# A change to a kernel

A Trainium2 kernel in raw Bass. Each change is traced through the code before it is run; then its result is given, and at the end why.

## The inputs

From the reference program:

~~~python
D_MODEL = 1024
BATCH = 1
SEQ = 256
DEPTH = 1
MEM_LEN = 256
POOL_WINDOWS = (2, 4, 8, 16)
POOL_GROUPS = 4
POOL_GROUP_DIM = D_MODEL // 8
POOL_DIM = POOL_GROUPS * POOL_GROUP_DIM
MLA_HEADS = 8
QK_NOPE_DIM = 128
QK_ROPE_DIM = 64
V_HEAD_DIM = 128
Q_LORA_RANK = 384
KV_LORA_RANK = 256
MLA_V_DIM = MLA_HEADS * V_HEAD_DIM
ROPE_THETA = 10000.0
Q_BLOCK = 128
XATTN_HEADS = 4
XATTN_HEAD_DIM = 128
XATTN_DIM = XATTN_HEADS * XATTN_HEAD_DIM
N_BRANCHES = 3
IN_SPLIT_SIZES = (POOL_DIM, Q_LORA_RANK, KV_LORA_RANK, QK_ROPE_DIM, XATTN_DIM, N_BRANCHES * D_MODEL)
D_IN = sum(IN_SPLIT_SIZES)
N_GROUPS = 4
EXPERTS_PER_GROUP = 8
N_EXPERTS = N_GROUPS * EXPERTS_PER_GROUP
TOP_K = 2
D_EXPERT = D_MODEL // 4
MOE_BLOCK = 128
RMS_EPS = 1e-6
NEG_INF = -1e30
N_HEADS = 16
HEAD_DIM = D_MODEL // N_HEADS
N_MIXERS = 2
CHUNK = 64
LEFT_CHUNKS = 8
BAND = (LEFT_CHUNKS + 1) * CHUNK
REL_CLIP = 128
N_REL = (CHUNK - 1) + REL_CLIP + 1
N_A_LAYERS = (DEPTH + N_MIXERS - 1) // N_MIXERS
def setup_inputs(seed=0):
    out = dict(first_inputs(seed))
    for name, value in second_inputs(seed + 1).items():
        if name != "x":
            out[name + "_2"] = value
    return out
def setup_inputs(seed=0):
    import zlib
    import numpy as np
    out = dict(_drawn_inputs(seed))
    spreads = {}
    factors = {'gate_b': 3.337,
     'mem_norm_g': 2.777,
     'b_router_group': 8.0,
     'b_router_expert': 2.71,
     'g_post_mix_2': 3.501,
     'g_pre_ffn_2': 3.595,
     'g_post_ffn_2': 4.84}
    for name, (base, spread) in spreads.items():
        noise = np.random.default_rng([zlib.crc32(name.encode()), seed]).standard_normal(out[name].shape)
        drawn = base * np.exp(spread * noise) if base else spread * noise
        out[name] = __import__('jax').numpy.asarray(drawn.astype(out[name].dtype))
    for name, factor in factors.items():
        out[name] = (out[name] * factor).astype(out[name].dtype)
    return out
~~~

## The kernel

This version passes the check below. Parts that the changes do not touch are left out, as marked.

~~~python
from contextlib import ExitStack
import numpy as np
import concourse.bass as bass
from concourse import mybir
F = mybir.dt.float32
FR = mybir.dt.float32r
I32 = mybir.dt.int32
ALU = mybir.AluOpType
# ... lines 9 to 16 stand in the diff
FILL_M = 2
FILL_B = (2, 1, 2, 1, 2, 1, 2, 1)
TILE_AT = {7: 0, 8: 1, 10: 2, 12: 3, 14: 4, 15: 5, 18: 6}
WARM = (24, 16, 32, 18)
# ... lines 21 to 52 left out
class Points:
# ... lines 54 to 58 left out
    def up(self, name, *key):
        if name not in self.sems:
            self.sems[name] = self.semaphore("p_" + name.replace(" ", "_"))
        n = self.count[name] = self.count.get(name, 0) + 1
        assert self.real or (name, key) not in self.value, (name, key)
        self.value[name, key] = n
        self.latest = (self.sems[name], n)
        return self.sems[name], 1
    def at(self, name, *key):
        return (self.sems[name], self.value[name, key]) if self.real else (None, 1)
    def own(self):
        return self.latest
class Counting:
# ... lines 72 to 74 left out
    wait_ge = then_inc = matmul = transpose = copy = activation = tensor_copy = tensor_tensor = nothing
# ... lines 76 to 79 left out
        self.unit, self.first, self.rows, self.k0, self.last = unit, first, rows, k0, last
class Weights:
    def __init__(self):
        self.units, self.pieces, self.run, self.raws, self.key, self.total = [], [], {}, {}, {}, {}
        self.dense_end = self.expert_end = None
    def split(self, key, *srcs):
        self.run[key], k0 = [], 0
        self.total[key] = sum(s.shape[1] for s in srcs)
        for src in srcs:
            k, n = src.shape[1], int(np.prod(src.shape[2:]))
            per = max(1, 1024 // n)
            for a in range(0, k, per):
                rows = min(per, k - a)
                self.run[key].append(len(self.pieces))
                self.pieces.append(Piece(len(self.units), a, rows, k0, k0 + rows == self.total[key]))
                k0 += rows
            self.units.append((src, (k, n), True))
    def whole(self, key, src):
        self.raws[key], self.key[len(self.units)] = len(self.units), key
# ... lines 99 to 110 stand in the diff
            self.before.append(ring[n][1] if n < len(ring) else u - len(ring))
        left = [u for u in range(self.expert_end - len(ring), self.expert_end) if self.slot[u] < RAW]
        for u in range(self.expert_end, len(self.units)):
            n = u - self.expert_end
            self.before.append(left[n] if n < RAW else u - RAW)
            self.slot.append(self.slot[self.before[u]])
        times = {}
        for z, (src, _, _) in zip(self.slot, self.units):
# ... lines 119 to 123 left out
def weights(w_in, w_uq, w_uk, w_uv, pool_w, w_mem_kv, w_br_pool, w_br_mla, w_br_mem, w_out, w_gate_e, w_up_e,
            w_down_e, w_qkv, w_o, w_gate, w_up, w_down, cst_pool):
    wt = Weights()
    def rows4(w, c0, c1):
        v = w.rearrange("(k p) n -> p k n", p=P)[:, :, c0:c1]
        return [v[:, a:min(a + 4, v.shape[1])] for a in range(0, v.shape[1], 4)]
# ... lines 130 to 134 left out
    wt.split("pool", *rows4(w_in[0], 0, 512))
    uq = w_uq[0].rearrange("(k p) (h c) -> p k h c", p=P, h=8)
    wt.split("uqr", uq[:, :, :, 128:192])
    wt.whole("poolc", cst_pool.rearrange("p (k n) -> p k n", k=8))
    wt.whole("poolw", pool_w[0].rearrange("g c d -> c g d"))
    for a in range(2):
        wt.split(("uqn", a), uq[:, :, 4 * a:4 * a + 4, 0:128])
# ... lines 142 to 152 stand in the diff
    for g in range(8):
        for key, w in (("eg", w_gate_e), ("eu", w_up_e), ("ed", w_down_e)):
            for n in range(4 * g, 4 * g + 4):
                wt.whole((key, n), w[0, n].rearrange("(p k) n -> p k n", p=P))
    wt.expert_end = len(wt.units)
    for c in (0, 2, 4, 1, 3, 5):
        wt.split(("qkv", c), *rows4(w_qkv[0], 512 * c, 512 * c + 512))
# ... lines 160 to 167 left out
    after = wt.pieces[wt.run["uv", 1][0]].unit
    wt.plan({wt.raws["poolc"]: after, wt.raws["poolw"]: after})
    return wt
def whole(steps):
    for _ in steps:
        pass
def beside(main, fill, n):
    for _ in main:
        for _ in range(n):
# ... lines 177 to 185 left out
def program(nc, ctx, x, mem, positions, gate_b, gvec, grow, w_route, b_route, rel_ext, cst, out, wt,
            w_gate_e, w_up_e, w_down_e, force_general):
    def sb(name, shape, dt=F):
        return ctx.enter_context(nc.sbuf_tensor(name, shape, dt))
    def sem(name):
        return ctx.enter_context(nc.semaphore(name))
    points = Points(sem)
    up, at, own = points.up, points.at, points.own
    bank = [ctx.enter_context(nc.psum_tensor(f"ps{i}", [P, 512], F)) for i in range(8)]
    raw = sb("raw", [P, RAW, 2048])
    with ExitStack() as rounded:
        wh, wl, fra, frb = (rounded.enter_context(nc.sbuf_tensor(n, s, FR)) for n, s in (
            ("wh", [P, PIECES, 1024]), ("wl", [P, PIECES, 1024]), ("fra", [P, 8192]), ("frb", [P, 4096])))
    ext = sb("ext", [P, EXT, 2048])
# ... lines 200 to 206 stand in the diff
    X = sb("X", [P, 2, 1024])
    H = sb("H", [P, 2, 1024])
    junk = sb("junk", [P, 1024])
    C = sb("C", [P, C_END])
    G = sb("G", [P, G_END])
    st = sb("st", [P, 96])
    big = sb("big", [P, 9984])
# ... lines 214 to 216 left out
    gb = sb("gb", [P, 2, 1024])
    rt = sb("rt", [P, 640])
    flag = sb("flag", [P, 1], I32)
    S = [S3[:, i, :] for i in range(3)]
# ... lines 221 to 226 left out
    def rms(name):
        k = st[:, RMS[name]:RMS[name] + 8]
        return k[:, 0:4], k[:, 4:8]
# ... lines 230 to 242 left out
    lat = big[:, 5888:6656].rearrange("p (i n) -> p i n", i=2)
    kr = big[:, 6656:6912].rearrange("p (i n) -> p i n", i=2)
    lat2 = big[:, 6912:7424].rearrange("p (i n) -> p i n", i=2)
    square_ = big[:, 7424:7936]
    fr = [big[:, a:a + 64].rearrange("p (i c) -> p i c", i=2) for a in (8000, 8064)]
    L3 = [big[:, 8448 + 512 * z:8960 + 512 * z] for z in range(3)]
    merged = big[:, 0:2048].rearrange("p (i n) -> p i n", i=2)
# ... lines 250 to 265 stand in the diff
    qT = big[:, 4096:6144].rearrange("p (t n) -> p t n", t=8)
    kT = big[:, 6144:8192].rearrange("p (t n) -> p t n", t=8)
    ah = [frb[:, 512 * z:512 * z + 512].rearrange("p (k n) -> p k n", k=2) for z in range(2)]
    al = [frb[:, 1024 + 512 * z:1536 + 512 * z].rearrange("p (k n) -> p k n", k=2) for z in range(2)]
# ... lines 270 to 277 left out
    AG = junk[:, 0:512].rearrange("p (k n) -> p k n", k=2)
    WC = S[0][:, 0:64].rearrange("p (i n) -> p i n", i=2)
    WD = S[0][:, 64:128].rearrange("p (i n) -> p i n", i=2)
# ... lines 281 to 287 stand in the diff
        n = wt.units[p.unit][1][1]
        return [t[:, q % PIECES, 0:p.rows * n].rearrange("p (k n) -> p k n", k=p.rows) for t in (wh, wl)]
# ... lines 290 to 296 stand in the diff
        if wt.units[u][2]:
            return at("wl", wt.final[u])
        key = wt.key[u]
        return at("taken", key[0], key[1] // 4) if key[0] in ("eg", "eu", "ed") else at("taken", key)
    s_load = {n: sem("s_" + n) for n in ("mem0", "mem1", "gvec", "cst", "x0", "x1", "pos", "gate0", "gate1", "gffn",
                                         "gfin", "wr", "br", "pm", "pf", "bias", "out")}
    def have(name, n=1):
        return s_load[name], 16 * n
    last = {key: run[-1] for key, run in wt.run.items()}
    LATE = wt.dense_pieces
    branches = [(br, c) for br in (0, 2, 1) for c in range(2)]
    f_go, f_w, f_t, f_h, f_g, f_s, f_a, f_y, f_end, f_done = (
        sem(n) for n in ("f_go", "f_w", "f_t", "f_h", "f_g", "f_s", "f_a", "f_y", "f_end", "f_done"))
# ... lines 310 to 316 left out
    def sync(e, real):
        def fetch(u):
            if wt.before[u] is not None:
                e.wait_ge(*released(wt.before[u]))
            src, dst = wt.units[u][0], slot_view(u)
            if len(src.shape) == 4:
                for a in range(src.shape[1]):
                    e.dma_start(dst[:, a, :].rearrange("p (b c) -> p b c", b=src.shape[2]), src[:, a]).then_inc(
                        s_slot[wt.slot[u]], 16)
            else:
                e.dma_start(dst, src).then_inc(s_slot[wt.slot[u]], 16)
        def load(name, dst, src):
            e.dma_start(dst, src).then_inc(s_load[name], 16)
        def gate_bias(n):
            br, c = branches[n]
            if n == 0:
                e.wait_ge(*mixed_at(3))
            elif n > 1:
                e.wait_ge(*at("biased", n - 2, 1))
# ... lines 336 to 338 left out
            load(f"gate{n % 2}", gbt[n % 2], gate_b[0, br:br + 1, 512 * c:512 * c + 512].to_broadcast([P, 512]))
        mv, xs, ov = (v.rearrange("a (i p) n -> p (a i) n", p=P) for v in (mem, x, out))
        for i in range(2):
# ... lines 342 to 368 stand in the diff
        flag_value = e.value_load(flag[0:1, 0:1], min_val=0, max_val=256)
        if real:
            with e.If(flag_value > limit):
                general_sync(e)
        for u in range(wt.expert_end, wt.expert_end + RAW):
            fetch(u)
# ... lines 375 to 384 left out
    def general_sync(e):
        e.wait_ge(*at("MO", 1, 1))
# ... lines 387 to 394 left out
    def tensor(e, real):
# ... lines 396 to 405 left out
        def turn(name, src, nt, banks, ready, freed="lo", only=None):
# ... lines 407 to 422 left out
        def tokens(key, d, y, freed, ready=(), later=()):
            yh, yl = y
            cols = wt.units[wt.pieces[wt.run[key][0]].unit][1][1]
            for q in wt.run[key]:
                p = wt.pieces[q]
                h, l = halves(q)
                for point in ready if p.k0 == 0 else later if p.k0 == 4 else ():
                    e.wait_ge(*point)
                e.wait_ge(*at("wl", q))
                if p.k0 == 0:
                    enter(2 * d, *freed, 0)
                order = [(kk, i) for kk in range(p.rows) for i in range(2)]
                for kk, i in sorted(order, key=lambda s: s[1]) if p.last else order:
                    if (p.k0 + kk, i) == (0, 1):
                        enter(2 * d + 1, *freed, 1)
                    k, sl = p.k0 + kk, slice(P * i, P * i + P)
                    t = two_term(bank[2 * d + i][:, 0:cols], ((yh[:, k, sl], h[:, kk]), (yl[:, k, sl], h[:, kk]),
                                                              (yh[:, k, sl], l[:, kk])), k == 0, k == wt.total[key] - 1)
                    if p.last and (kk, i) == (p.rows - 1, 0):
                        t.then_inc(*up("piece", q, 0))
                t.then_inc(*up("piece", q))
                yield
        def features(key, b0, y, freed, ready=(), later=()):
            yh, yl = y
            m = wt.units[wt.pieces[wt.run[key][0]].unit][1][1] // P
            for q in wt.run[key]:
# ... lines 449 to 461 left out
                t.then_inc(*up("piece", q))
# ... lines 463 to 479 left out
        e.wait_ge(*have("cst"))
# ... lines 481 to 539 left out
        def pooling():
            yield from tokens("pool", 1, hT, ("kept", "u"))
            for g in range(5):
# ... lines 543 to 552 left out
                if g:
                    yield
                    h = g - 1
                    enter(6 + h % 2, "mixed kept", h)
                    e.wait_ge(*at("kept", "pT", h))
                    if h == 0:
                        e.wait_ge(*landed(wt.raws["poolw"]))
# ... lines 560 to 575 stand in the diff
                e.wait_ge(*at("kept", "v", 1, 1))
                e.wait_ge(*at("kr"))
            for i in range(2):
                o, sl, n = causal_parts(bank[b])[i], slice(P * i, P * i + P), P * (i + 1)
# ... lines 580 to 590 left out
        causal = (0, 128, 256)
        mid = middle()
        mixed_ = mixed()
        beside(attention("x", 4, x_scores, (0, 256, 128, 384), x_values), mixed_, FILL_X)
# ... lines 595 to 603 stand in the diff
        out0 = tokens(("out", 0), 1, mo, ("x1", 0), [at("lo", "merged", 0, 1)], [at("lo", "merged", 4, 1)])
        for _ in range(2):
            next(out0)
        turn("merged", merged, 8, (6, 7), [[at("merged", 5, 1)], []], only=(4,))
        whole(out0)
        out1 = tokens(("out", 1), 0, mo, ("x1", 1))
# ... lines 610 to 637 left out
        def gather(g):
            z = g % 2
            e.wait_ge(*at("sel", g))
# ... lines 641 to 650 left out
        def gather_weights(g):
            enter(1, "CM", g)
            e.wait_ge(*at("sel weights", g))
            for i in range(2):
                t = e.transpose(bank[1][:, P * i:P * i + P], sel[g % 2][:, 256 + P * i:384 + P * i], ident)
            t.then_inc(*up("CM turned", g))
        def experts(g):
            enter(0, "expert a", g)
            for half_, key in enumerate(("eg", "eu")):
                for n in range(4):
                    e.wait_ge(*landed(wt.raws[key, 4 * g + n]))
                for kk in range(8):
                    if half_ == 0 and kk % 4 == 0:
                        e.wait_ge(*at(("XE act", "XE dve")[kk // 4], g))
# ... lines 665 to 687 left out
        def combine(g):
            for c in range(2):
                e.wait_ge(*at(("YE act", "YE dve")[c], g))
# ... lines 691 to 733 left out
        def r_values(h):
# ... lines 735 to 739 left out
            causal_values(bank[6 + b][o:o + 64, 0:256], H[:, 0, 64 * h:64 * h + 64],
                          H[:, 1, 64 * h:64 * h + 64], PT[h % 2]).then_inc(*up("values", "r", h))
        def wide(q, acc, freed, y, first, final, ready):
            h, l = halves(q)
            e.wait_ge(*ready)
# ... lines 745 to 762 left out
        for step, _ in enumerate(attention("r", 16, r_scores, causal, r_values)):
# ... lines 764 to 811 left out
    def scalar(e, real):
        split, limit_q = [0], [LATE]
        def split_to(n):
            while split[0] <= min(n, limit_q[0] - 1):
                q = split[0]
                p = wt.pieces[q]
                if p.first == 0:
                    e.wait_ge(*landed(p.unit))
                if q == LATE:
                    e.wait_ge(*at("combined", 1, 1))
                if q >= PIECES:
                    e.wait_ge(*at("piece", q - PIECES))
                e.copy(halves(q)[0], piece_view(q)).then_inc(*up("wh", q))
                split[0] += 1
        def stream(key):
            for q in wt.run[key]:
                split_to(q + AHEAD)
                yield
        def square(acc, part, scratch, *point):
            e.activation(scratch[:, 0:part.shape[-1]], part, ACT.Square, accum_out=acc).then_inc(*up("squared", *point))
        def keep(dst, b, key, *point):
            e.wait_ge(*key)
            e.copy(dst, b).then_inc(*up("kept", *point))
        def two(b):
            return bank[b][:, :].rearrange("p (j n) -> p j n", j=2)
        def high(name, dst, nt, banks, gcol, only=None):
            n = 0
            for a in range(0, nt, 4) if only is None else only:
                for i in range(2):
# ... lines 841 to 850 left out
                    t.then_inc(*up("hi", name, a, i))
        def attention(name, heads, width, exps, finish):
            for step in range(heads + 3):
                if 0 <= step - 2 < heads:
                    h = step - 2
                    e.wait_ge(*at("turned", name, h))
                    e.copy(PT[h % 2][:, 0:width], bank[5][:, 0:width]).then_inc(*up("PT", name, h))
# ... lines 858 to 875 left out
        def finish(name, dst):
            def take(h):
                e.wait_ge(*at("values", name, h))
                e.copy(dst[:, h, :], bank[6 + h % 2][:, 0:256]).then_inc(*up("out hi", name, h))
            return take
        e.wait_ge(*have("mem0"))
        square(rms("mem")[0][:, 0:1], H[:, 0, :], junk, "mem", 0)
        e.wait_ge(*have("gvec"))
# ... lines 884 to 886 left out
        e.wait_ge(*have("x0"))
# ... lines 888 to 900 left out
        def latents():
            yield from stream("qd")
            for i in range(2):
                e.wait_ge(*(at("piece", last["qd"], 0) if i == 0 else at("piece", last["qd"])))
# ... lines 905 to 911 left out
            for i in range(2):
                e.wait_ge(*at("piece", last["kvd"]))
# ... lines 914 to 918 left out
            for i in range(2):
                for j in range(2):
                    t = e.activation(ck[0][:, j, P * i:P * i + P], bank[6][:, 256 * i + P * j:256 * i + P * j + P], ACT.Copy,
                                     scale=G[:, G_KV + j:G_KV + j + 1])
                t.then_inc(*up("hi", "lat2", 0, i))
            yield True
            yield from stream("uqr")
            for i in range(2):
                yield True
                e.wait_ge(*at("qr turned", i))
                e.copy(qrT[:, :, P * i:P * i + P], bank[6 + i][:, :].rearrange("p (j n) -> p j n", j=4)).then_inc(
# ... lines 930 to 945 left out
        def pooling():
            yield from stream("pool")
            for i in range(2):
                keep(uu[:, i, :], bank[2 + i][:, :], at("piece", last["pool"]), "u", i)
            for g in range(5):
                if g < 4:
                    keep(pT[:, g, :], bank[4 + g % 2][:, 0:256], pooled(g), "pT", g)
                if g:
# ... lines 954 to 970 stand in the diff
        beside(attention("x", 4, 512, x_exps, finish("x", ym[0])), mixed_, FILL_X)
# ... lines 972 to 980 stand in the diff
        out0 = stream(("out", 0))
        for _ in range(2):
            next(out0)
        high("merged", mo[0], 8, (6, 7), None, only=(4,))
        whole(out0)
        out1 = stream(("out", 1))
# ... lines 987 to 996 left out
        for i in range(2):
            v = H[:, 0, :] if i == 0 else H[:, 1, :].rearrange("p (k c) -> p k c", k=8)[:, :, 0:64]
            e.activation(v, v, ACT.Copy, scale=rms("h2")[1][:, i:i + 1]).then_inc(*up("h2", i))
# ... lines 1000 to 1006 left out
        def gather(g):
            e.wait_ge(*at("gathered", g, 0))
            e.copy(XE[g % 2][:, 0:4, :], bank[2][:, :].rearrange("p (j n) -> p j n", j=4)).then_inc(*up("XE act", g))
        gather(0)
        for g in range(8):
# ... lines 1012 to 1017 left out
            e.wait_ge(*at("CM turned", g))
            e.copy(CM[z], bank[1][:, 0:256]).then_inc(*up("CM", g))
# ... lines 1020 to 1022 left out
            e.copy(AT[z], bank[1][:, 0:256]).then_inc(*up("AT", g))
            e.wait_ge(*at("down", g))
            e.copy(YE[0], bank[2][:, :]).then_inc(*up("YE act", g))
        if real:
            with e.If(flag_value > limit):
                general_scalar(e)
        limit_q[0] = len(wt.pieces)
        e.wait_ge(*at("MO", 0, 1))
        square(rms("fin")[0][:, 0:1], MO[:, 0, :], junk, "fin", 0)
        split_to(LATE)
        for i in range(2):
            e.wait_ge(*at("block 1", i))
            e.wait_ge(*(at("squared", "fin", 0) if i == 0 else at("squared", "pre", 0)))
            square(rms("pre")[0][:, i:i + 1], X[:, i, :], junk, "pre", i)
        high("pre", hT[0], 8, (4, 5, 6, 7), G_MIX2)
        def qk(c, d):
            yield from stream(("qkv", c))
# ... lines 1040 to 1050 left out
        def r_finish(h):
            if h % 2:
                k = h // 2
                e.wait_ge(*at("values", "r", h))
                e.copy(mT[0][:, k, :], bank[6 + k % 2][:, 0:256]).then_inc(*up("out hi", "r", h))
# ... lines 1056 to 1059 left out
        for step, _ in enumerate(attention("r", 16, 384, causal_exps("r"), r_finish)):
# ... lines 1061 to 1069 left out
        for i in range(2):
            for c in range(2):
                e.wait_ge(*(at("piece", q_o) if (i, c) == (1, 1) else at("piece", q_o, i, c)))
# ... lines 1073 to 1081 left out
        for c in range(12):
            z = c % 2
            if c < 11:
                whole(stream(("fg", c)))
                e.wait_ge(*at("piece", last["fg", c]))
                if c:
                    e.wait_ge(*at("al", c - 1))
                e.activation(S[0], bank[4 + 2 * z][:, :], ACT.Silu).then_inc(*up("silu", c, 0))
                whole(stream(("fu", c)))
                e.wait_ge(*at("a", c, 0))
                e.copy(ah[z].rearrange("p k n -> p (k n)"), S[1]).then_inc(*up("ah", c))
# ... lines 1093 to 1095 left out
        for i in range(2):
            for c in range(2):
                e.wait_ge(*(at("piece", q_f) if (i, c) == (1, 1) else at("piece", q_f, i, c)))
# ... lines 1099 to 1110 left out
    def vector(e, real):
        split, limit_q = [0], [LATE]
# ... lines 1113 to 1119 left out
        def stream(key):
            for q in wt.run[key]:
                split_to(q + AHEAD)
                yield
        def square(acc, part, *point):
            e.tensor_tensor_reduce(scr[:, 0:part.shape[-1]], part, part, 1.0, 0.0, ALU.mult, ALU.add, acc).then_inc(
                *up("squared dve", *point))
        def scaled(name, dst, src, i):
            e.wait_ge(*at("root", name, i))
            e.tensor_scalar(dst[:, i, :], src[:, i, :], rms(name)[1][:, i:i + 1], None, ALU.mult).then_inc(
                *up("scaled", name, i))
        def low(name, dst, nt, banks, gcol, only=None):
            n = 0
            for a in range(0, nt, 4) if only is None else only:
                for i in range(2):
# ... lines 1135 to 1138 left out
                    e.wait_ge(*at("hi", name, a, i))
# ... lines 1140 to 1174 left out
        def m_soften(h):
            e.wait_ge(*at("scores", "m", h))
            e.scalar_tensor_tensor(S[h % 3][:, 0:384], bank[4][:, 0:384], float(192 ** -0.5),
                                   C[:, C_MASK:C_MASK + 384], ALU.mult, ALU.add).then_inc(*up("masked", "m", h))
            e.wait_ge(*own())
            causal_maximum("m", h)
        def finish(name, dst):
            def take(h):
                e.wait_ge(*at("out hi", name, h))
                e.tensor_tensor(dst[1][:, h, :], bank[6 + h % 2][:, 0:256],
                                dst[0][:, h, :].bitcast(F), ALU.subtract).then_inc(*up("finished", name, h))
            return take
        e.wait_ge(*have("mem1"))
# ... lines 1188 to 1193 left out
        e.wait_ge(*have("x1"))
# ... lines 1195 to 1199 left out
        e.wait_ge(*have("pos"))
        e.wait_ge(*have("cst"))
# ... lines 1202 to 1205 left out
        t.then_inc(*up("angle", "raw"))
        for f, shift in ((0, 0.25), (1, 0.0)):
            o = cs[:, f, :, :]
            e.wait_ge(*own())
            e.tensor_scalar(fr[1], fr[0], float(1 / (2 * np.pi)), shift, ALU.mult, ALU.add).then_inc(*up("angle", f, "turns"))
            for c in (MAGIC, -MAGIC):
                e.wait_ge(*own())
                e.tensor_scalar(fr[1], fr[1], c, None, ALU.add).then_inc(*up("angle", f, c))
            for n, c in enumerate((TWO_PI_1, TWO_PI_2, TWO_PI_3)):
                e.wait_ge(*own())
                e.scalar_tensor_tensor(o, fr[1], -c, fr[0] if n == 0 else o, ALU.mult, ALU.add).then_inc(*up("angle", f, n))
            if f == 0:
                e.wait_ge(*own())
                e.tensor_scalar(o, o, float(np.pi / 2), None, ALU.add).then_inc(*up("angle", f, "cosine"))
# ... lines 1220 to 1224 left out
        def latents():
# ... lines 1226 to 1228 left out
            for i in range(2):
                e.tensor_scalar(lat[:, i, :], bank[2 + i][:, 0:384], rms("q")[1][:, i:i + 1], None, ALU.mult).then_inc(
# ... lines 1231 to 1251 left out
            e.wait_ge(*at("hi", "lat2", 0, 1))
# ... lines 1253 to 1265 left out
            for i in range(2):
# ... lines 1267 to 1272 left out
                e.wait_ge(*(at("piece", last["uqr"], 0) if i == 0 else at("piece", last["uqr"])))
# ... lines 1274 to 1281 left out
                e.tensor_tensor(o[:, :, 32:64], tc, td, ALU.add).then_inc(*up("q turns", i))
# ... lines 1283 to 1290 left out
        def pooling():
            yield from stream("pool")
            for g in range(5):
# ... lines 1294 to 1329 stand in the diff
        beside(attention("x", 4, x_soften, x_parts, finish("x", ym)), mixed_, FILL_X)
# ... lines 1331 to 1339 stand in the diff
        out0 = stream(("out", 0))
        for _ in range(2):
            next(out0)
        low("merged", mo, 8, (6, 7), None, only=(4,))
        whole(out0)
        out1 = stream(("out", 1))
        def first_residual(c, i):
            xs = X[:, i, 512 * c:512 * c + 512]
            e.wait_ge(*(at("piece", last["out", c], 0) if i == 0 else at("piece", last["out", c])))
            e.tensor_tensor(xs, xs, bank[(2, 0)[c] + i][:, :], ALU.add).then_inc(*up("x1", c, i))
# ... lines 1350 to 1353 left out
        def gains(c, i):
            k8 = slice(64 * c, 64 * c + 64)
            e.tensor_tensor(H[:, i, :].rearrange("p (k c) -> p k c", k=8)[:, :, k8],
                            X[:, i, :].rearrange("p (c k) -> p k c", k=8)[:, :, k8],
                            gb[:, 0, :].rearrange("p (c k) -> p k c", k=8)[:, :, k8], ALU.mult).then_inc(*up("h2 gains", c, i))
        for i in range(2):
            first_residual(0, i)
        e.wait_ge(*have("wr"))
# ... lines 1362 to 1366 left out
        e.wait_ge(*have("gffn"))
# ... lines 1368 to 1380 left out
        e.wait_ge(*have("br"))
        e.wait_ge(*at("root", "h2", 0))
        for i in range(2):
            e.wait_ge(*at("logits", i))
            e.scalar_tensor_tensor(L[:, i, :], bank[2 + i][:, 0:36], rms("h2")[1][:, i:i + 1], brow, ALU.mult, ALU.add).then_inc(
# ... lines 1386 to 1418 left out
        e.tensor_scalar(PX, M, -1000.0, 1000.0, ALU.mult, ALU.add).then_inc(*routed())
# ... lines 1420 to 1425 left out
        e.tensor_tensor(PX, PX, bank[0][:, 0:64].rearrange("p (i n) -> p i n", i=2), ALU.add).then_inc(*up("ranked"))
# ... lines 1427 to 1441 left out
        def select(g):
            z = g % 2
            s = [sel[z][:, a:a + 128].rearrange("p (e s) -> p e s", e=4) for a in (0, 128, 256, 384)]
            if g > 1:
                e.wait_ge(*at("CM turned", g - 2))
# ... lines 1447 to 1449 left out
            t.then_inc(*up("sel", g))
# ... lines 1451 to 1455 left out
            t.then_inc(*up("sel weights", g))
        def gather(g):
            e.wait_ge(*at("gathered", g, 1))
            e.tensor_copy(XE[g % 2][:, 4:8, :], bank[3][:, :].rearrange("p (j n) -> p j n", j=4)).then_inc(*up("XE dve", g))
# ... lines 1460 to 1465 left out
        for g in range(8):
# ... lines 1467 to 1477 left out
            e.tensor_copy(YE[1], bank[3][:, :]).then_inc(*up("YE dve", g))
        for i in range(2):
            for c in range(2):
                cols = slice(512 * c, 512 * c + 512)
                e.wait_ge(*at("combined", i, c))
                e.tensor_tensor(MO[:, i, cols], X[:, i, cols], bank[4 + 2 * i + c][:, :], ALU.add).then_inc(*up("MO", i, c))
# ... lines 1484 to 1487 left out
        e.wait_ge(*at("MO", 1, 1))
# ... lines 1489 to 1493 left out
            e.scalar_tensor_tensor(X[:, i, :], MO[:, i, :], rms("fin")[1][:, i:i + 1], gb[:, 1, :], ALU.mult,
                                   ALU.mult).then_inc(*up("block 1", i))
# ... lines 1496 to 1523 left out
        for step, _ in enumerate(attention("r", 16, r_soften, causal_parts, r_finish)):
# ... lines 1525 to 1532 left out
        def add_normed(name, row, ready):
            e.wait_ge(*ready)
            for i in range(2):
# ... lines 1536 to 1541 left out
                e.tensor_tensor(X[:, i, :], X[:, i, :], H[:, i, :], ALU.add).then_inc(*up("added", name, i))
# ... lines 1543 to 1547 left out
        for c in range(12):
            z = c % 2
            if c < 11:
                whole(stream(("fg", c)))
                whole(stream(("fu", c)))
                e.wait_ge(*at("piece", last["fu", c]))
# ... lines 1554 to 1556 left out
                e.tensor_tensor(S[1], S[0], bank[5 + 2 * z][:, :], ALU.mult).then_inc(*up("a", c, 0))
# ... lines 1558 to 1563 left out
    def general_vector(e):
        e.wait_ge(*at("YE act", 7))
        e.wait_ge(*at("MO", 1, 1))
        e.tensor_copy(WC, W).then_inc(f_end, 1)
        e.wait_ge(f_end, 1)
        e.tensor_copy(MO, X[:, :, :]).then_inc(f_end, 1)
        e.wait_ge(f_end, 2)
        e.sem_clear(f_end)
        with e.Fori(0, 32):
# ... lines 1573 to 1578 left out
            for i in range(2):
                for c in range(2):
                    o = MO[:, i, 512 * c:512 * c + 512]
                    e.scalar_tensor_tensor(o, bank[2 + 2 * i + c][:, :], WC[:, i, 0:1], o, ALU.mult,
                                           ALU.add).then_inc(f_end, 1)
# ... lines 1584 to 1590 left out
    def gpsimd(e, real):
        def root(name, i, width, n=1, more=False):
            ss, r = rms(name)
            if more:
                e.tensor_tensor(ss[:, i:i + n], ss[:, i:i + n], ss[:, i + 2:i + 2 + n], ALU.add).then_inc(*up("sum", name, i))
                e.wait_ge(*own())
            e.tensor_scalar(ss[:, i:i + n], ss[:, i:i + n], 1.0 / width, EPS, ALU.mult, ALU.add).then_inc(
# ... lines 1598 to 1600 left out
        e.memset(gb[:, 0, 0:P], 0.0).then_inc(*up("zeroed"))
# ... lines 1602 to 1613 left out
        e.wait_ge(*at("squared", "fin", 0))
        root("fin", 0, 1024)
        e.wait_ge(*at("squared dve", "fin"))
# ... lines 1617 to 1620 left out
        e.wait_ge(*have("bias"))
# ... lines 1622 to 1638 left out
    def _(e):
# ... lines 1640 to 1642 left out
    def _(e):
# ... lines 1644 to 1646 left out
    def _(e):
# ... lines 1648 to 1650 left out
    def _(e):
# ... lines 1652 to 1654 left out
    def _(e):
        points.begin()
        gpsimd(e, True)
def kernel(**inputs):
# ... lines 1659 to 1670 left out
    arrays = {
# ... lines 1672 to 1679 left out
        "grow": np.ascontiguousarray(np.stack([a["ffn_norm_g"][0], a["final_norm_g"], a["g_post_mix_2"][0],
                                               a["g_post_ffn_2"][0]])),
        "w_route": np.ascontiguousarray(route.reshape(8, P, 36).transpose(1, 0, 2)).reshape(P, 288),
# ... lines 1683 to 1689 stand in the diff
    build(nc, *args)
    r = _run(nc, [{f"in_{n}": v for n, v in arrays.items()}], core_ids=[0])
    return r.results[0]["out_0"]
~~~

## The check

Each version is built for the chip and then run in the instruction-level simulator with its race detector on. The run must end, and the outputs must be finite and agree with the reference within bounds. A version can fail by a data race, a semaphore race, a deadlock, NaN or inf, wrong values, a read of memory that it has not written, or a refusal by the build. The simulator fills memory that was never written with NaN and refuses most reads of bytes that still belong to an earlier tile.

## Change 1, to the kernel above

~~~diff
--- before.py
+++ after.py
@@ -9,8 +9,10 @@
 ACT = mybir.ActivationFunctionType
 AX = mybir.AxisListType.X
 P = 128
-RAW = 6
+RAW = 7
+DENSE = 5
 EXT = 10
+BIG = 3
 PIECES = 4
 AHEAD = 3
 FILL_X = 2
@@ -99,12 +101,14 @@
         self.units.append((src, tuple(src.shape[1:]), False))
     def plan(self, held):
         freed = sorted(range(self.dense_end), key=lambda u: (held.get(u, u), u))
-        self.slot, self.before, self.nth = list(range(RAW)), [None] * RAW, []
-        for u in range(RAW, self.dense_end):
-            self.before.append(freed[u - RAW])
-            self.slot.append(self.slot[freed[u - RAW]])
-        left = [(self.slot[u], u) for u in freed[-RAW:]]
-        ring = [(RAW + z, None) for z in (4, 5, 6, 7)] + left + [(RAW + z, None) for z in (0, 1, 2, 3, 8, 9)]
+        self.slot, self.before, self.nth = list(range(DENSE)), [None] * DENSE, []
+        for u in range(DENSE, self.dense_end):
+            self.before.append(freed[u - DENSE])
+            self.slot.append(self.slot[freed[u - DENSE]])
+        self.early = ([(z, None) for z in range(DENSE, RAW)] + [(RAW + EXT + z, None) for z in range(BIG)]
+                      + [(RAW + z, None) for z in (8, 9, 6, 7)])
+        left = [(self.slot[u], u) for u in freed[-DENSE:]]
+        ring = self.early + left + [(RAW + z, None) for z in (4, 5, 0, 1, 2, 3)]
         for u in range(self.dense_end, self.expert_end):
             n = u - self.dense_end
             self.slot.append(ring[n % len(ring)][0])
@@ -142,11 +146,17 @@
     for key, w in (("uk", w_uk), ("uv", w_uv)):
         for a in range(2):
             wt.split((key, a), w[0].rearrange("(k p) n -> p k n", p=P)[:, :, 512 * a:512 * a + 512])
-    for br, w in ((0, w_br_pool), (2, w_br_mem), (1, w_br_mla)):
+    def gate(br, c):
+        col = 1728 + 1024 * br + 512 * c
+        wt.split(("gate", br, c), *rows4(w_in[0], col, col + 512))
+    for br, w in ((0, w_br_pool), (2, w_br_mem)):
         for c in range(2):
-            col = 1728 + 1024 * br + 512 * c
-            wt.split(("gate", br, c), *rows4(w_in[0], col, col + 512))
+            gate(br, c)
             wt.split(("br", br, c), *rows4(w[0], 512 * c, 512 * c + 512))
+    for c in range(2):
+        gate(1, c)
+    for c in range(2):
+        wt.split(("br", 1, c), *rows4(w_br_mla[0], 512 * c, 512 * c + 512))
     for c in range(2):
         wt.split(("out", c), *rows4(w_out[0], 512 * c, 512 * c + 512))
     wt.dense_end, wt.dense_pieces = len(wt.units), len(wt.pieces)
@@ -200,7 +210,7 @@
     hT = [fra[:, a:a + 2048].rearrange("p (t n) -> p t n", t=8) for a in (0, 2048)]
     mT = [fra[:, a:a + 2048].rearrange("p (t n) -> p t n", t=8) for a in (4096, 6144)]
     ym = [frb[:, a:a + 1024].rearrange("p (t n) -> p t n", t=4) for a in (0, 1024)]
-    mo = [frb[:, a:a + 2048].rearrange("p (t n) -> p t n", t=8) for a in (0, 2048)]
+    mo = [fra[:, a:a + 2048].rearrange("p (t n) -> p t n", t=8) for a in (0, 2048)]
     yp = [frb[:, a:a + 1024].rearrange("p (t n) -> p t n", t=4) for a in (2048, 3072)]
     cq = [fra[:, a:a + 768].rearrange("p (t n) -> p t n", t=3) for a in (4096, 4864)]
     ck = [fra[:, a:a + 512].rearrange("p (t n) -> p t n", t=2) for a in (5632, 6144)]
@@ -250,16 +260,16 @@
     uu = big[:, 2048:3072].rearrange("p (i n) -> p i n", i=2)
     pT = gb[:, 0, :].rearrange("p (g n) -> p g n", g=4)
     gbt = [gb[:, 0, 0:512], gb[:, 0, 512:1024]]
-    gt = [gb[:, 1, 0:512], gb[:, 1, 512:1024]]
+    gts = [[gb[:, 1, 0:512], gb[:, 1, 512:1024]], [S[0], S[1]]]
     wr = junk[:, 512:800].rearrange("p (k n) -> p k n", k=8)
     brow = rt[:, 16:52]
     x1T = big[:, 512:2560].rearrange("p (t n) -> p t n", t=8)
     h2T = x1T
-    MO = big[:, 2560:4608].rearrange("p (i n) -> p i n", i=2)
-    sel = [big[:, 4608 + 512 * z:5120 + 512 * z] for z in range(2)]
-    XE = [big[:, 5632 + 1024 * z:6656 + 1024 * z].rearrange("p (t n) -> p t n", t=8) for z in range(2)]
-    CM = [big[:, 7680 + 256 * z:7936 + 256 * z] for z in range(2)]
-    YE = [big[:, 8192 + 512 * c:8704 + 512 * c] for c in range(2)]
+    XE = [big[:, 1024 * z:1024 * z + 1024].rearrange("p (t n) -> p t n", t=8) for z in range(2)]
+    CM = [big[:, 2048 + 256 * z:2304 + 256 * z] for z in range(2)]
+    sel = [big[:, 2560 + 512 * z:3072 + 512 * z] for z in range(2)]
+    YE = [junk[:, 512 * c:512 * c + 512] for c in range(2)]
+    MO = ext[:, 8, :].rearrange("p (i n) -> p i n", i=2)
     AE = [S[0][:, 0:256], S[1][:, 0:256]]
     AT = [S[0][:, 256:512], S[1][:, 256:512]]
     bias = big[:, 0:4096].rearrange("p (h n) -> p h n", h=16)
@@ -281,7 +291,12 @@
     wg_, wu_, wd_ = raw[:, 0, :], raw[:, 1, :], raw[:, 2, :]
     def slot_view(u):
         z, (k, n) = wt.slot[u], wt.units[u][1]
-        v = raw[:, z, 0:k * n] if z < RAW else ext[:, z - RAW, 0:k * n]
+        if z < RAW:
+            v = raw[:, z, 0:k * n]
+        elif z < RAW + EXT:
+            v = ext[:, z - RAW, 0:k * n]
+        else:
+            v = big[:, 3840 + 2048 * (z - RAW - EXT):3840 + 2048 * (z - RAW - EXT) + k * n]
         return v.rearrange("p (k n) -> p k n", k=k)
     def halves(q):
         p = wt.pieces[q]
@@ -290,7 +305,7 @@
     def piece_view(q):
         p = wt.pieces[q]
         return slot_view(p.unit)[:, p.first:p.first + p.rows, :]
-    s_slot = [sem(f"s_slot{z}") for z in range(RAW + EXT)]
+    s_slot = [sem(f"s_slot{z}") for z in range(RAW + EXT + BIG)]
     def landed(u):
         return s_slot[wt.slot[u]], wt.nth[u]
     def released(u):
@@ -342,27 +357,41 @@
             load(f"mem{i}", H[:, i, :], mv[:, i, :])
         load("gvec", G[:, :], gvec)
         load("cst", C[:, :], cst)
-        for u in range(RAW):
+        for u in range(DENSE):
             fetch(u)
         for i in range(2):
             load(f"x{i}", X[:, i, :], xs[:, i, :])
         load("pos", posi[:, :], positions)
         load("br", brow, b_route.to_broadcast([P, 36]))
-        bias_at = {wt.pieces[wt.run["gate", br, c][0]].unit + 7: n for n, (br, c) in enumerate(branches)}
-        for u in range(RAW, wt.dense_end):
+        def first_unit(*key):
+            return wt.pieces[wt.run[key][0]].unit
+        bias_at = {first_unit("gate", br, c) + DENSE + 1: n for n, (br, c) in enumerate(branches)}
+        early = wt.dense_end
+        for u in range(DENSE, wt.dense_end):
             if u in bias_at:
                 gate_bias(bias_at[u])
             fetch(u)
+            if u in (first_unit("uqn", 0), first_unit("uk", 0)):
+                fetch(early)
+                early += 1
+            if bias_at.get(u) == 4:
+                for _ in range(BIG):
+                    fetch(early)
+                    early += 1
+            if u == first_unit("gate", 1, 1) + DENSE:
+                e.wait_ge(*at("piece", last["br", 2, 1]))
+                for _ in range(2):
+                    fetch(early)
+                    early += 1
         assert all(u < wt.dense_end for u in bias_at), bias_at
-        for u in range(wt.dense_end, wt.expert_end):
+        e.wait_ge(*at("piece", last["br", 1, 1]))
+        for u in range(early, wt.expert_end):
             n = u - wt.dense_end
-            if n == 0:
-                e.wait_ge(*at("piece", last["br", 1, 1]))
-            if n == 4:
+            if n == len(wt.early):
                 e.wait_ge(*at("merged", 5, 1))
                 load("gffn", gb[:, 0, :], grow[0:1, :].to_broadcast([P, 1024]))
                 load("gfin", gb[:, 1, :], grow[1:2, :].to_broadcast([P, 1024]))
-            if n == 10:
+            if n == len(wt.early) + DENSE:
                 e.wait_ge(*at("piece", last["out", 1]))
             fetch(u)
         e.wait_ge(*at("counted"))
@@ -560,16 +589,15 @@
                     e.matmul(bank[6 + h % 2][:, 0:256], slot_view(wt.raws["poolw"])[:, h, :],
                              pT[:, h, :], start=True, stop=True).then_inc(
                                  *(up("mixed", h) if h < 3 else up("taken", "poolw")))
+        def gate(n):
+            yield from tokens(("gate", *branches[n]), 1, hT, ("biased", n))
         def branch(n, y, ready):
-            br, c = branches[n]
-            yield from tokens(("gate", br, c), 1, hT, ("biased", n))
-            yield from tokens(("br", br, c), 0, y, ("gated", n), [ready])
+            yield from tokens(("br", *branches[n]), 0, y, ("gated", n), [ready])
         def middle():
             yield from pooling()
-            for n in range(2):
-                yield from branch(n, yp, at("yp", 3))
-            for n in range(2, 4):
-                yield from branch(n, ym, at("finished", "x", 3))
+            for n in range(4):
+                yield from gate(n)
+                yield from branch(n, *((yp, at("yp", 3)) if n < 2 else (ym, at("finished", "x", 3))))
         def m_scores(h, b):
             enter(b, "masked", "m", h)
             if h == 0:
@@ -595,9 +623,11 @@
         whole(mixed_)
         beside(attention("m", 8, m_scores, causal, m_values), mid, FILL_M)
         whole(mid)
+        whole(gate(4))
+        whole(gate(5))
         whole(branch(4, mT, at("finished", "m", 7)))
         tail = branch(5, mT, at("finished", "m", 7))
-        for _ in range(5):
+        for _ in range(2):
             next(tail)
         turn("merged", merged, 8, (4, 5), [[at("merged", 4, 1)], []], only=(0,))
         whole(tail)
@@ -954,17 +984,18 @@
                     yield
                     h = g - 1
                     e.wait_ge(*at("mixed kept", h))
-                    e.copy(yp[0][:, h, :], gt[h % 2][:, 0:256]).then_inc(*up("yp hi", h))
+                    e.copy(yp[0][:, h, :], gts[0][h % 2][:, 0:256]).then_inc(*up("yp hi", h))
+        def gate(n):
+            yield from stream(("gate", *branches[n]))
+            for i, g in enumerate(gts[n // 5]):
+                e.wait_ge(*at("biased", n, i))
+                e.activation(g, g, ACT.Tanh, scale=0.5).then_inc(*up("tanh", n, i))
         def branch(n):
-            br, c = branches[n]
-            yield from stream(("gate", br, c))
-            for i in range(2):
-                e.wait_ge(*at("biased", n, i))
-                e.activation(gt[i], gt[i], ACT.Tanh, scale=0.5).then_inc(*up("tanh", n, i))
-            yield from stream(("br", br, c))
+            yield from stream(("br", *branches[n]))
         def middle():
             yield from pooling()
             for n in range(4):
+                yield from gate(n)
                 yield from branch(n)
         mid = middle()
         mixed_ = mixed()
@@ -972,9 +1003,11 @@
         whole(mixed_)
         beside(attention("m", 8, 384, causal_exps("m"), finish("m", mT[0])), mid, FILL_M)
         whole(mid)
+        whole(gate(4))
+        whole(gate(5))
         whole(branch(4))
         tail = branch(5)
-        for _ in range(5):
+        for _ in range(2):
             next(tail)
         high("merged", mo[0], 8, (4, 5), None, only=(0,))
         whole(tail)
@@ -1294,36 +1327,40 @@
                 if g:
                     yield
                     h = g - 1
-                    tv = gt[h % 2][:, 0:256]
+                    tv = gts[0][h % 2][:, 0:256]
                     e.wait_ge(*mixed_at(h))
                     e.tensor_scalar(tv, bank[6 + h % 2][:, 0:256], G[:, G_POOL + h:G_POOL + h + 1], None,
                                     ALU.mult).then_inc(*up("mixed kept", h))
                     e.wait_ge(*at("yp hi", h))
                     e.tensor_tensor(yp[1][:, h, :], tv, yp[0][:, h, :].bitcast(F), ALU.subtract).then_inc(*up("yp", h))
+        def gate(n):
+            br, c = branches[n]
+            q = last["gate", br, c]
+            yield from stream(("gate", br, c))
+            e.wait_ge(*have(f"gate{n % 2}", n // 2 + 1))
+            for i, g in enumerate(gts[n // 5]):
+                e.wait_ge(*(at("piece", q, 0) if i == 0 else at("piece", q)))
+                if i == 0 and n < 5:
+                    e.wait_ge(*(at("yp", 3) if n == 0 else at("gated" if n < 3 else "merged", n - 1, 1)))
+                e.tensor_tensor(g, bank[2 + i][:, :], gbt[n % 2], ALU.add).then_inc(*up("biased", n, i))
         def branch(n):
             br, c = branches[n]
-            gate, tile = last["gate", br, c], last["br", br, c]
-            yield from stream(("gate", br, c))
-            e.wait_ge(*have(f"gate{n % 2}", n // 2 + 1))
-            for i in range(2):
-                e.wait_ge(*(at("piece", gate, 0) if i == 0 else at("piece", gate)))
-                if i == 0:
-                    e.wait_ge(*(at("yp", 3) if n == 0 else at("gated" if n < 3 else "merged", n - 1, 1)))
-                e.tensor_tensor(gt[i], bank[2 + i][:, :], gbt[n % 2], ALU.add).then_inc(*up("biased", n, i))
+            q = last["br", br, c]
             yield from stream(("br", br, c))
-            for i in range(2):
+            for i, g in enumerate(gts[n // 5]):
                 m = merged[:, i, 512 * c:512 * c + 512]
                 e.wait_ge(*at("tanh", n, i))
-                e.tensor_scalar(gt[i], gt[i], 0.5, 0.5, ALU.mult, ALU.add).then_inc(*up("gate", n, i))
+                e.tensor_scalar(g, g, 0.5, 0.5, ALU.mult, ALU.add).then_inc(*up("gate", n, i))
                 e.wait_ge(*own())
-                e.wait_ge(*(at("piece", tile, 0) if i == 0 else at("piece", tile)))
-                e.tensor_tensor(gt[i] if br else m, gt[i], bank[i][:, :], ALU.mult).then_inc(*up("gated", n, i))
+                e.wait_ge(*(at("piece", q, 0) if i == 0 else at("piece", q)))
+                e.tensor_tensor(g if br else m, g, bank[i][:, :], ALU.mult).then_inc(*up("gated", n, i))
                 if br:
                     e.wait_ge(*own())
-                    e.tensor_tensor(m, m, gt[i], ALU.add).then_inc(*up("merged", n, i))
+                    e.tensor_tensor(m, m, g, ALU.add).then_inc(*up("merged", n, i))
         def middle():
             yield from pooling()
             for n in range(4):
+                yield from gate(n)
                 yield from branch(n)
         mid = middle()
         mixed_ = mixed()
@@ -1331,9 +1368,11 @@
         whole(mixed_)
         beside(attention("m", 8, m_soften, causal_parts, finish("m", mT)), mid, FILL_M)
         whole(mid)
+        whole(gate(4))
+        whole(gate(5))
         whole(branch(4))
         tail = branch(5)
-        for _ in range(5):
+        for _ in range(2):
             next(tail)
         low("merged", mo, 8, (4, 5), None, only=(0,))
         whole(tail)
@@ -1683,7 +1722,7 @@
         "b_route": np.ascontiguousarray(np.concatenate([a["b_router_group"], a["b_router_expert"]], axis=1)),
         "rel_ext": np.ascontiguousarray(rel_ext), "cst": c, "cst_pool": pool,
     }
-    nc = _bacc.Bacc("TRN2", target_bir_lowering=False, num_devices=1)
+    nc = _bacc.Bacc("TRN2", target_bir_lowering=False, num_devices=1, dynamic_dma_scratch_size=1024)
     args = [nc.dram_tensor(f"in_{n}", v.shape, _mybir.dt.from_np(v.dtype), kind="ExternalInput").ap()
             for n, v in arrays.items()]
     args.append(nc.dram_tensor("out_0", (1, 256, 1024), _mybir.dt.float32, kind="ExternalOutput").ap())
~~~

### Trace

1. Diff by hunk.
 - Constants: `RAW` 6→7, new `DENSE = 5`, `BIG = 3`.
 - `plan`: dense units cycle over 5 raw slots; the expert ring starts with `early` (raw 5,6; big 0..2; ext 8,9,6,7), then 5 left slots, then ext 4,5,0,1,2,3.
 - `weights`: both gates of branch 1 precede both of its `br` units.
 - `mo` moves from `frb` to `fra[0:4096]`.
 - `gts[1]` is `S[0], S[1]`; `XE`, `CM`, `sel` move low in `big`; `YE` moves to `junk`; `MO` to `ext[:, 8]`.
 - `slot_view` and `s_slot` gain the big slots.
 - `sync`: early fetches, moved bias loads, moved waits.
 - tensor, scalar, vector: `gate` split from `branch`, gates 4 and 5 first, `tail` advanced 2 instead of 5.
 - Build: `dynamic_dma_scratch_size=1024`.

2. Space. `raw` grows by 2048·4 = 8192 B per partition. The Trainium skill's SBUF page counts 16 KiB per partition of DMA-descriptor scratch, and the new argument asks for far less. Big slot 2 ends at 3840 + 3·2048 = 9984, the exact width of `big`. No refusal is visible here.

3. Ring. Its length is 2+3+4+5+6 = 20, each slot 2048 floats; an expert unit is 8·256 or 2·1024 = 2048. The last 20 units cover every slot once, so `left` at `expert_end` has raw 5, 6 and the 5 others, 7 = `RAW`. `for u in range(wt.expert_end, wt.expert_end + RAW)` matches.

4. Dense queue. Let G be the first unit of gate (0,0). Units are: gate 2, br 1 for four branches (G..G+11), gates G+12..G+15, br 1 G+16..G+19, out G+20..G+23. `bias_at` keys are first+6: G+6, 9, 12, 15, 18, 20, all distinct and below G+24. Can sync stall for ever? `gate_bias(4)` at G+18 waits for `biased` (2,1), needing units up to G+9. At G+19 the wait for `last["br", 2, 1]` needs G+11 and bias 2, loaded at G+12. `gate_bias(5)` waits for `biased` (3,1). Fetch G+20 waits for the split of G+15, which needs gate 4 drained by `biased` (4,·), whose bias came at G+18. No cycle.

5. Early fetches. Raw 5 and 6 carry no dense unit. Ext maps onto the rounded buffers: 0..3 are `wh`/`wl`, 4,5 are `fra[0:4096]`, 6,7 are `mT`, 8,9 are `frb`. Ext 8,9 wait for the last branch-2 piece, the last read of `ym`; `yp` is read earlier on the same engine, whose matmuls complete in program order by the TensorE page. Ext 6,7 wait for the last `br` 1,1 piece. Ext 4,5 and 0..3 come at n = 14, after `last["out", 1]`. Early counts are 2+3+2 = 7, then n = 7, 8 after the branch-1 wait, and n = 9 = `len(wt.early)` waits for `merged` 5,1. All covered.

6. Big slots. They are fetched after `biased` (2,1). Is the m attention still using `big` there? Fill yields: pooling 8, branches 0 and 1 six each give 20, gate 2 takes 21..24, so `biased` 2 runs on the 25th advance. If each of the 11 attention steps yields once, they give 22 advances; whether `mid` is advanced before them is in left-out lines, so the order on vector is not shown. The definitions between 230 and 242, and of `scr`, are left out; a user of `big` above 3840 among them cannot be excluded or shown.

7. Gates 4 and 5. `gate(5)` enters banks 2,3 after `biased` 4; its values go to `S[0], S[1]`, so gate 4's in `gts[0]` survive until branch 4. `tanh` waits for `biased`, and `e.wait_ge(*at("tanh", n, i))` precedes the vector update. Banks 0,1 pass from branch 4 to 5 by `gated`. Two advances of `tail` put two of the four `br` pieces before the transpose, replacing four gate pieces plus one. `mo` now covers `hT`, whose last reader, gate 5, precedes the transposes on tensor. Order and values hold.

8. `MO` in ext 8. Occupants are n = 5, 25, 45, 65, 85; 85 is an `eg` unit of group 7, read before `combined`. Vector writes `MO` only after `combined`, so this closes by the wait at `e.wait_ge(*at("combined", i, c))`.

9. `XE` and `CM` lie over `x1T` (512:2560). The logits matmuls read `x1T` before any gather matmul on tensor, and `XE` is written after `gathered`. Closed for the ordinary path; the general path's use of `h2T` is left out.

10. `YE` in `junk`: who else writes those bytes? `wr` and `AG` lie there; `wr` is consumed by the logits before group 0. A further user is scalar's scratch: `square(rms("fin")[0][:, 0:1], MO[:, 0, :], junk, "fin", 0)`, which writes all 1024 columns. Its only new wait is `e.wait_ge(*at("MO", 0, 1))`. The vector loop runs i outer, c inner: `MO` (0,0), (0,1), (1,0), (1,1). So `MO` (0,1) has waited for `combined` (0,0) and (0,1) only.

11. Tensor's last `combine(7)` is `for c in range(2)` with `YE act` then `YE dve`. The matmul lines are left out, but c is the outer loop, so the natural increments are (0,0), (1,0), (0,1), (1,1). `combined` (0,1) is then the third increment of `combine(7)` and (1,1) the fourth. The matmul for (1,1) reads `YE[1]`, columns 512..1023 of `junk`, after the third has been posted. The scalar wait for `combined` (1,1) exists only in `split_to` (`if q == LATE`), called on the line after the square.

12. Could another scalar wait cover it? The last printed ones in the group loop are `CM turned` and `down` of group 7, both before the combine reads. The general branch runs only under its `If`. Before the change `YE` was `big[8192:9216]`, disjoint from `junk`, so no wait was needed. Vector's add from bank 5 takes finite time, but that is timing and not an order; the architecture page states that engines run in parallel and meet only through semaphores.

13. Weighing. Queue order, ring reuse, the `mo` move and the gate split are covered by printed waits. The move of `YE` into scalar's scratch leaves a write after read between tensor's final combine and the `fin` square without an order. With finite data the values may even come out right, but the race detector should report it. Forecast: a data race on `junk` between `YE[1]` and the square; the remaining doubt is the hidden inner loop of `combine`.

Verdict before the run: it fails with a data race (chance of passing: 14 in 100).

### Result

The version failed with a data race.

~~~text
RaceCondition: Single-core race (core 0)
WRITE(junk) without proper synchronization with prior op READ(junk) which is PE instruction #2215, but this WRITE is only synchronized with PE instructions through #2214.
Prior Instruction I-3206 :  PE Matmult out=[dt.float32@ps7_set:[[512, 128], [1, 512]]] in=[dt.float32@junk_set+512:[[1024, 128], [1, 512]], dt.float32@big_set+2432:[[9984, 128], [1, 128]]] start_tensor_calc=False stop_tensor_calc=True tile_size=(128, 128) tile_position=(0, 0)  update:S[p_combined]++1
Current Instruction I-6226 : ACT Activation wait:S[p_MO]>=2 out=[dt.float32@junk_set:[[1024, 128], [1, 1024]], dt.float32@st_set+40:[[96, 128], [1, 1]]] in=[dt.float32@ext_set+16384:[[20480, 128], [1, 1024]], 0, 1, 0] func=ActivationFunctionType.Square  update:S[p_squared]++1
~~~

## Trying a fix

Steps 10 to 12 found it: #2215 is the final `combine(7)` matmul for (1,1), into `ps7`, reading `YE[1]` at `junk_set+512`. The ACT write waits only for `S[p_MO]>=2`, which reaches PE #2214. The square must also wait for `combined` (1,1).

~~~diff
--- before.py
+++ after.py
@@ -1062,4 +1062,5 @@
         limit_q[0] = len(wt.pieces)
         e.wait_ge(*at("MO", 0, 1))
+        e.wait_ge(*at("combined", 1, 1))
         square(rms("fin")[0][:, 0:1], MO[:, 0, :], junk, "fin", 0)
         split_to(LATE)
~~~

The wait for `combined` (1,1) puts every read of `YE` before the square, and `MO` (0,1) still covers its input. It cannot deadlock: `YE act` 7 is already issued, and that matmul needs nothing later from the scalar engine. No space or count changes. The doubt is a later fault in left-out lines, such as the bias load or the general path over the moved tiles; that risk is moderate. Chance of passing: 77 in 100.

The patched version passed the check.

The run confirms that the added wait for `combined` (1,1) closes the race; the patched version was not run on a chip. It cures the fault, since that wait is the order the shared `junk` bytes lacked. It gives up the overlap of the `fin` square of row block 0 with the tail of the last combine, and keeps every line of the change. Whether the check takes the general path is not printed, so the pass says nothing certain of it.

## Why change 1 failed

A write that reuses bytes has to be ordered after the last read of them, not after an earlier step of the loop that reads them. The race detector applies that rule, and the Trainium skill's architecture page calls unsynced concurrent access to the same memory a real hazard, so a chip is exposed too. Before the change `YE` lay in `big`, away from the scratch. Vector's add for (0,1) stands between `combined` (0,1) and the square, but it gives no order against the matmul for (1,1). Whether a chip would show wrong values was not tried.

The trace in hindsight. Steps 10 to 12 decided it: the right buffer, the right pair and the only intervening wait. The message bears out the order that step 11 inferred, (0,1) before (1,1). Steps 6 and 11 rested on left-out lines and said so.

No second fault was named. The doubt of step 6 about `big` is settled for the checker, since the patched version passes with the big slots unchanged.

To carry over. When a buffer is moved onto an area that another engine uses as throwaway scratch, find each later scratch write and check that it is ordered after the last read of the new tenant, by its own wait or by one before it, and not only after an earlier part of the same loop.
